# A change to a kernel

A Trainium2 kernel in raw Bass. Each change is traced through the code before it is run; then its result is given, and at the end why.

## The inputs

From the reference program:

~~~python
D_MODEL = 1024
BATCH = 1
SEQ = 256
DEPTH = 1
D_MIX = 1024
HG_HEADS = 4
HG_KDIM = 128
HG_VDIM = 128
HG_WIDTH = HG_HEADS * HG_VDIM
HG_CHUNK = 64
SW_HEADS = 4
SW_HDIM = 64
SW_WIDTH = SW_HEADS * SW_HDIM
SW_PATTERNS = ((128, 1), (512, 4), (2048, 16))
SW_BLOCK = 128
RK_HEADS = 4
RK_HDIM = 64
RK_WIDTH = RK_HEADS * RK_HDIM
RK_DECAY_LORA = 64
RK_AAA_LORA = 64
RK_MV_LORA = 32
RK_GATE_LORA = 128
RK_GN_EPS = 64e-5
HG_IN = 4 * HG_WIDTH
SW_IN = 3 * SW_WIDTH
RK_IN = 3 * RK_WIDTH + RK_DECAY_LORA + RK_AAA_LORA + RK_GATE_LORA
N_IN = HG_IN + SW_IN + RK_IN
D_FF = 2816
CONV_W = 3
PLE_DIM = 256
NORM_EPS = 1e-6
MEM_LEN = 256
EPS = 1e-6
NEG_INF = -1e30
CONV_WIDTH = 512
CONV_KERNEL = 31
NSA_HEADS = 8
HEAD_DIM = 64
NSA_WIDTH = NSA_HEADS * HEAD_DIM
NSA_KV_GROUPS = 2
HEADS_PER_GROUP = NSA_HEADS // NSA_KV_GROUPS
KV_WIDTH = NSA_KV_GROUPS * HEAD_DIM
MIX_WIDTH = CONV_WIDTH + NSA_WIDTH
ROT_DIM = HEAD_DIM // 4
ROPE_THETA = 500000.0
CMP_BLOCK = 32
CMP_STRIDE = 16
def setup_inputs(seed=0):
    out = dict(first_inputs(seed))
    for name, value in second_inputs(seed + 1).items():
        if name != "x":
            out[name + "_2"] = value
    return out
def setup_inputs(seed=0):
    import zlib
    import numpy as np
    out = dict(_drawn_inputs(seed))
    spreads = {}
    factors = {'norm_mix_g': 3.71,
     'norm_ffn_g': 4.109,
     'norm_ple_g': 8.0,
     'final_norm_g': 2.787,
     'hgrn_gnorm_g': 7.196,
     'rwkv_w2': 8.0,
     'rwkv_a0': 4.623,
     'rwkv_a2': 5.119,
     'rwkv_k_k': 6.656,
     'rwkv_k_a': 4.307,
     'rwkv_ln_w': 8.0,
     'rwkv_ln_b': 8.0,
     'ffn_conv_b': 4.439,
     'mix_norm_g_2': 5.917,
     'conv_dw_b_2': 3.35,
     'conv_ln_g_2': 6.249,
     'conv_ln_b_2': 7.512,
     'cmp_pos_2': 8.0,
     'cmp_b1_2': 8.0,
     'cmp_b2_2': 8.0,
     'mem_q_norm_g_2': 8.0,
     'mem_kv_norm_g_2': 8.0,
     'peer_norm_g_2': 8.0,
     'peer_w_q_2': 4.173,
     'peer_sub_keys_2': 4.145,
     'peer_u_2': 4.582,
     'peer_v_2': 4.157,
     'final_norm_g_2': 2.823}
    for name, (base, spread) in spreads.items():
        noise = np.random.default_rng([zlib.crc32(name.encode()), seed]).standard_normal(out[name].shape)
        drawn = base * np.exp(spread * noise) if base else spread * noise
        out[name] = jnp.asarray(drawn.astype(out[name].dtype))
    for name, factor in factors.items():
        out[name] = (out[name] * factor).astype(out[name].dtype)
    return out
~~~

## The kernel

This version passes the check below. Parts that the changes do not touch are left out, as marked.

~~~python
import concourse.bass as bass
import numpy as np
from concourse import mybir
from contextlib import ExitStack
F32 = mybir.dt.float32
F32R = mybir.dt.float32r
BF16 = mybir.dt.bfloat16
I32 = mybir.dt.int32
U32 = mybir.dt.uint32
ALU = mybir.AluOpType
ACT = mybir.ActivationFunctionType
AX = mybir.AxisListType
P = 128
T = 256
TT = T // P
D = 1024
KD = D // P
CW = 512
UNIT = 1024
UNITS = 4
EPS = 1e-6
# ... lines 22 to 30 left out
CONV_K, CONV_T = 31, 4
CONV_PE = 20
NSA_H, NSA_G, NSA_D = 8, 2, 64
CMP_B, CMP_S = 32, 16
N_CMP = (T - CMP_B) // CMP_S + 1
ROPE_HALF = 8
ROPE_THETA = 500000.0
MEM_H = 4
PEER_H, PEER_K, PEER_TOP = 8, 128, 16
N_RET = PEER_H * PEER_TOP
LEVELS = 6
MASKS = LEVELS + 5
# ... lines 43 to 48 stand in the diff
                "rrmmmhhrrmmrrrddddhdrdhrrhddrhhrddhhhhddhhhddhdrhddhhhrrhhhhrhhhrdhhdhdddddhhhhddhdddhhddddrdrddddhd"
                "drhrdrdrdhdhrddddhrhrddddhddddrdrdddhrrrrhddrddhdrhrhhrhrdhddddddrddddhddddddddrddddddddrrdddddrdddd"
                "ddddddddddddrhm")
MEMORY_ORDER = ("dddnddddndddndndddddddaaddabbdddaabddabdddbaddbdaddaabeebbbedffeddddfddeddfddddddfedddfeeffddeeffddddddd"
                "dddddddddddddddddddddabef")
BY_HALVES = ((0, 0), (0, 1), (1, 0), (1, 1), (0, 2), (0, 3), (1, 2), (1, 3))
LAST_QUARTER_LAST = ((0, 0), (0, 1), (1, 0), (1, 1), (0, 2), (1, 2), (0, 3), (1, 3))
MIXERS_2_ORDER = ("nnddnddddddqnnddnddddnqddnddddddddddddddddddddddddkkcqqdddkdddddddddqdkkqdddddddddqtddkkkdddddcckqkd"
                  "dddkkdqkkkctkqkdddccqkckqdqkdtdtkkdctdqqttttttdcktktddtqdctttttctkdddtcddqqktkttdtdkqdcdddcqtttttkdq"
                  "ctdcqtttkcttkkcctcccqqddttckddcqkkqttttkccctctttqttqqcktttdtqttttttddddttdcttccccccccdktckdqddddddkc"
                  "qdqcccckccqdcddddccdkkckqttqcddddkddckccqqqkcckktqcqcq")
STREAM = {}
# ... lines 61 to 66 left out
N_CHUNKS = _at
def columns_plan():
    plan, at = {}, 0
    for name, n in (("norm_mix_g", 8), ("norm_ffn_g", 8), ("norm_ple_g", 8), ("rwkv_mu", 8), ("rwkv_w0", 2),
# ... lines 71 to 74 left out
                    ("peer_norm_g_2", 8), ("final_norm_g", 8), ("eps", 1), ("gn_eps", 1), ("one", 1)):
# ... lines 76 to 80 left out
def shape_constants():
# ... lines 82 to 84 left out
    first = []
# ... lines 86 to 89 left out
    first.append(np.eye(P))
    same = i[:, None] // RK_C == i[None] // RK_C
    first.append(same & (i[:, None] < i[None]))
    first.append(same & (i[:, None] <= i[None]))
    first.append(i[:, None] // RK_N == i[None] // RK_N)
    first.append(from_left_to_right(RK_C))
    first.append(np.broadcast_to(np.arange(D) % HG_C != 0, (P, D)))
# ... lines 97 to 102 left out
    first.append(np.stack([i < RK_N, i >= RK_N], 1))
# ... lines 104 to 107 left out
    second.append(np.broadcast_to(inv, (P, ROPE_HALF)))
    join = lambda parts: np.ascontiguousarray(np.concatenate([np.asarray(a, np.float32) for a in parts], 1))
    return join(always), join(first), join(second)
CONSTS = shape_constants()
class Lane:
# ... lines 113 to 117 left out
    def wait(self, *needs):
        for need in needs:
            if need is None or need[1] <= 0:
                continue
            sem, value = need
            if self.known.get(id(sem), 0) < value:
                self.known[id(sem)] = value
                self.steps.append(lambda e, sem=sem, value=value: e.wait_ge(sem, value))
    def do(self, f, *needs, own=None):
        self.wait(*needs)
        if self.chained if own is None else own:
            self.wait(self.now())
        self.n += 1
        self.last[self.strand] = self.n
        self.steps.append(lambda e: f(e).then_inc(self.sem, 1))
        return self.now()
    def quiet(self, f, *needs):
        self.wait(*needs)
        self.steps.append(f)
# ... lines 137 to 139 left out
class Banks:
    def __init__(self, pairs):
        self.pairs, self.free, self.strand = pairs, [()] * (2 * len(pairs)), "main"
        self.turn = {"main": 0}
        self.range = {"main": (4, 4)}
    def take(self, n=1):
        lo, count = self.range[self.strand]
        turn = self.turn[self.strand]
        if n == 2 and turn % 2:
            turn += 1
        at = lo + turn % count
        self.turn[self.strand] = turn + n
        needs = [x for b in range(at, at + n) for x in self.free[b]]
        return at, self.pairs[at // 2][:, at % 2 * 512:(at % 2 + n) * 512], needs
    def release(self, at, n, *tokens):
        for b in range(at, at + n):
            self.free[b] = tokens
def build(nc, stream, cols, rows, consts0, consts1, consts2, x, mem, positions, small_w, cmp_w1, cmp_w2, peer_keys, p_t, out):
    ctx = ExitStack()
    with ctx:
        def sb(name, shape, dt=F32):
            return ctx.enter_context(nc.sbuf_tensor(name, shape, dt))
        def sem(name):
            return ctx.enter_context(nc.semaphore(name))
        raw = [sb(f"raw{i}", [P, UNIT]) for i in range(UNITS)]
# ... lines 165 to 169 left out
        xn = sb("xn", [P, TT, D])
        col = sb("col", [P, N_COLS])
        row = sb("row", [P, D])
        ident_iota = sb("ident_iota", [P, 2 * P])
        picks = sb("picks", [P, 3, T])
        ss = sb("ss", [P, 40])
        ident, iota = ident_iota[:, 0:P], ident_iota[:, P:2 * P]
# ... lines 177 to 179 left out
        banks = Banks([ps_chunk[0][:, :], ps_chunk[1][:, :], misc[:, 0:1024], misc[:, 1024:2048]])
        s_w = [sem(f"s_w{i}") for i in range(UNITS)]
        s_hi1, s_hi = sem("s_hi1"), sem("s_hi")
        s_lo1, s_lo = sem("s_lo1"), sem("s_lo")
# ... lines 184 to 192 left out
        def c(name, i=0, n=1):
            return col[:, COLS[name][0] + i:COLS[name][0] + i + n]
        def r(plan, name):
            at, n = plan[name]
            return row[:, at:at + n]
        memory_of = ExitStack()
        places = {}
        def phase(name, *tensors):
            memory_of.close()
            for key, shape, dt in tensors:
                places[key] = memory_of.enter_context(nc.sbuf_tensor(f"{name}_{key}", shape, dt))
# ... lines 204 to 223 left out
        def mm(out, lhsT, rhs, start=True, stop=True):
            return lambda e: e.matmul(out, lhsT, rhs, start=start, stop=stop, skip_group_check=True)
        def interleave(until=None, **strands):
            live = [name for name in strands if name not in through]
            for name in live:
                if name not in rows_at:
                    banks.range[name], banks.turn[name], rows_at[name] = strands[name][:2], 0, 0
# ... lines 231 to 236 left out
            while live and until not in through:
                for name in list(live):
                    switch(name)
                    for _ in range(strands[name][3]):
                        if name in live and next(strands[name][2], "end") == "end":
                            live.remove(name)
                            through.append(name)
# ... lines 244 to 246 left out
        def weave(order, **strands):
            for name, (lo, n, _) in strands.items():
                banks.range[name], banks.turn[name], rows_at[name] = (lo, n), 0, 0
# ... lines 250 to 267 left out
                lane.strand = "main"
                lane.last["main"] = lane.n
        through = []
        rows_at = {"main": 0}
        def rows_from(base):
            moved, rows_at[banks.strand] = base != rows_at[banks.strand], base
            return pe.now() if moved else None
        sent = {}
        def load(name, dst, src, *needs):
            if name not in sent:
                sent[name] = [sem("s_load_" + name), 0]
            group = sent[name]
            group[1] += 16
# ... lines 281 to 293 stand in the diff
                    e.wait_ge(s_lo1, i * UNITS + (q + 1 - UNITS))
                    e.wait_ge(s_lo, i * UNITS + (q + 1 - UNITS))
                    put(q, i * UNITS + q)
        sp.wait(*have_x)
        sp.steps.append(feed)
        def over_chunks(lane, first, count, body):
            def run(e):
                n, end = first, first + count
                while n < end and (n == first or n % 2):
                    body(e, n % 2, n, n // 2)
                    n += 1
                pairs = (end - n) // 2
# ... lines 306 to 313 left out
            lane.steps.append(run)
        widths = {STREAM["w_in token"][0] + 2: RK_H * RK_N, STREAM["w_in_2 token"][0] + 1: 280}
        def split_hi(e, q, n, width=CW):
            e.wait_ge(s_w[q], n * 16 + 16)
            for part, used_up, made in ((0, s_use1, s_hi1), (1, s_use, s_hi)):
                if not isinstance(n, int) or UNITS * n + q >= 2:
                    e.wait_ge(used_up, n * UNITS + (q - 1))
                s = slice(part * CW, part * CW + width)
                e.activation(w_hi[q % 2][:, s], raw[q][:, s], ACT.Copy).then_inc(made, 1)
        def split_lo(e, q, n, parts=(0, 1), width=CW):
            for part, high, made in [((0, s_hi1, s_lo1), (1, s_hi, s_lo))[i] for i in parts]:
                e.wait_ge(high, n * UNITS + (q + 1))
                s = slice(part * CW, part * CW + width)
                e.tensor_tensor(w_lo[q % 2][:, s], raw[q][:, s], w_hi[q % 2][:, s].bitcast(F32),
                                ALU.subtract).then_inc(made, 1)
        halves_of_unit = ((0, s_lo1, s_use1), (1, s_lo, s_use))
        split_ahead = [1]
        def split_chunks(first, count, act_hooks=(), dve_hooks=(), more=0, ahead=2, act_lead={}, dve_lead={}):
            begin = split_ahead[0]
            split_ahead[0] = ahead
            for lane, split, hooks, lead in ((act, split_hi, act_hooks, act_lead), (dve, split_lo, dve_hooks, dve_lead)):
# ... lines 335 to 352 left out
                def run(e, body=body, split=split, hooks=hooks):
# ... lines 354 to 356 left out
                    if pairs > 2:
                        for _ in range(2):
# ... lines 359 to 377 left out
                lane.steps.append(run)
            chunk_at[0] = first + count
        def product3(e, o, stationary, moving, start, stop, low_x=None):
            for i, (a, b) in enumerate(((0, 0), (1, 0), (0, 1)) if low_x is None else ((0, 0), (0, 1), (1, 0))):
                if i == 2 and low_x is not None:
# ... lines 383 to 400 left out
        def multiply(name, token_major, by_k=(), between=None):
# ... lines 402 to 404 left out
            def first_two(e, slot, n):
# ... lines 406 to 412 left out
                for o, w in units:
                    for part, _, used_up in halves_of_unit:
# ... lines 415 to 465 left out
        def woven_split(u, second=True):
# ... lines 467 to 470 left out
            act.quiet(lambda e: split_hi(e, u % UNITS, u // UNITS, width))
            pool.quiet(lambda e: split_lo(e, u % UNITS, u // UNITS, (0,), width))
            if second:
                dve.quiet(lambda e: split_lo(e, u % UNITS, u // UNITS, (1,), width))
        def woven_products(u, n, q, part, some, token_major, ps, left, x_made=None, tile_end=False):
            width = widths.get(n, CW)
            w = (w_hi[u % 2], w_lo[u % 2])
            _, made, used_up = halves_of_unit[part]
# ... lines 479 to 501 left out
            pe.quiet(run)
        def woven_first_two(u, ps, left, by_k, i):
# ... lines 504 to 517 left out
            pe.quiet(high if i < 4 else low)
        def woven_first_halves(u, ps, left, by_k, i):
# ... lines 520 to 537 left out
            pe.quiet((high((0,), (0, 1, 2, 3)), high((1,), (0, 1, 2, 3)), high((0, 1), (4, 5)), high((0, 1), (6, 7)),
                      low(0, 0), low(0, 1), low(1, 0), low(1, 1))[i])
        def dense(first, count, token_major, evac, *needs, by_k=(), pairs=1, func=lambda n: ACT.Copy, midway=None,
# ... lines 541 to 547 left out
            def evacuate(u):
                n, q = divmod(u, UNITS)
                width = widths.get(n, CW)
                for b in ((0, 1) if token_major and q == UNITS - 1 else (q // 2,) if not token_major and q % 2 else ()):
                    s = slice(b * CW, b * CW + width)
# ... lines 553 to 565 left out
                    if scale is None:
                        act.quiet(run)
                    elif token_major:
                        act.quiet(lambda e, run=run, b=b: run(e, scale=scale[0](b)), *scale[1])
                    else:
                        dve.quiet(by_token, *scale[1])
                        if func(n) != ACT.Copy:
                            scaled_at[0] += 1
                            act.quiet(in_place)
# ... lines 575 to 593 left out
            for u in units:
# ... lines 595 to 603 left out
                while scale is not None and u % UNITS == UNITS - 1 and not scale[1]:
# ... lines 605 to 634 left out
        PART, BIAS, ROOT, INV = 0, 4, 6, 8
        diagonal = picks[:, 0, :].rearrange("p (t n) -> p t n", t=TT)
        s_part, s_sum = sem("s_part"), sem("s_sum_h")
        parts_made, sums_made = [0], [0]
        def square(t, cols, at, *needs):
            return act.do(lambda e: e.activation(xn[:, t, cols], h[:, t, cols], ACT.Square, accum_out=ss[:, at:at + 1]),
                          *needs, own=False)
        def prepare_root():
            act.quiet(lambda e: e.activation(ss[:, 15:16], c("one"), ACT.Sqrt))
        def inverse_root(squared, bias, *needs, scale=1.0 / D):
            made = []
            for t in range(TT):
                root = act.do(lambda e, t=t: e.activation(ss[:, ROOT + t:ROOT + t + 1], ss[:, 2 + t:3 + t], ACT.Sqrt,
                                                          scale=scale, bias=bias(t)), squared[t](), *needs, own=False)
                dve.do(lambda e, t=t: e.reciprocal(ss[:, INV + t:INV + t + 1], ss[:, ROOT + t:ROOT + t + 1]), root)
                made.append(dve.do(lambda e, t=t: e.tensor_scalar(diagonal[:, t, :], ident, ss[:, INV + t:INV + t + 1],
                                                                  None, ALU.mult)))
            return made
        def keep_warm(n):
            at, ps, free = banks.take()
            pe.wait(*free)
            for _ in range(n):
# ... lines 657 to 673 stand in the diff
                by_k += into_x(taken[b][1][:, i * T:(i + 1) * T], k, gain, [turned[b]] + [by_k[k - 2][1] for _ in range(i)])
                if i:
                    banks.release(taken[b][0], 1, by_k[k][1])
            return by_k
        class HalfOfX:
            def __init__(self, src, k0, gain):
                self.src, self.k0, self.gain = src, k0, gain
                kept, banks.strand = banks.strand, "main"
                self.taken = [banks.take() for _ in range(2)]
                banks.strand = kept
                self.high, self.low, self.turned = {}, {}, {}
            def place(self, k):
                b, i = (k - self.k0) % 2, (k - self.k0) // 2
                return b, self.taken[b][1][:, i * T:(i + 1) * T]
            def tiles(self):
                return [self.k0 + i for i in range(4)]
            def turn(self, *ready):
                for t in range(TT):
                    for k in (self.k0, self.k0 + 2, self.k0 + 1, self.k0 + 3):
                        b, o = self.place(k)
                        self.turned[b] = pe.do(lambda e, k=k, t=t, o=o: e.transpose(
                            o[:, t * P:(t + 1) * P], self.src[:, t, k * P:(k + 1) * P], ident),
                            ready[t], *self.taken[b][2])
            def turned_by(self, s_done, s_ready):
                free = [need for b in range(2) for need in self.taken[b][2]]
                def between(e):
                    for sem, value in free:
                        e.wait_ge(sem, value)
                    for t in range(TT):
                        e.wait_ge(s_ready[t], 1)
                        for k in (self.k0, self.k0 + 2, self.k0 + 1, self.k0 + 3):
                            b, o = self.place(k)
                            last = e.transpose(o[:, t * P:(t + 1) * P], self.src[:, t, k * P:(k + 1) * P], ident)
                    last.then_inc(s_done, 1)
                self.turned = {b: (s_done, 1) for b in range(2)}
                return between
            def highs(self):
                for k in self.tiles():
                    b, o = self.place(k)
                    self.high[k] = act.do(lambda e, k=k, o=o: e.activation(x_hi[:, k, :], o, ACT.Copy, scale=self.gain(k)),
                                          self.turned[b], own=False)
            def lows(self, *some):
                for k in some or self.tiles():
                    b, o = self.place(k)
                    self.low[k] = dve.do(lambda e, k=k, o=o: e.scalar_tensor_tensor(
                        out=x_lo[:, k, :], in0=o, scalar=self.gain(k), in1=x_hi[:, k, :].bitcast(F32),
                        op0=ALU.mult, op1=ALU.subtract), self.high[self.k0 + 2 + b], own=False)
                    if k >= self.k0 + 2:
                        banks.release(self.taken[b][0], 1, self.low[k])
# ... lines 723 to 728 left out
        def squares_of_tile(t, at, *needs, scratch=None):
            return act.do(lambda e: e.activation(xn[:, t, :] if scratch is None else scratch, h[:, t, :], ACT.Square,
                                                 accum_out=ss[:, at + t:at + t + 1]), *needs, own=False)
        def turn(srcs, needs, evac, rows_out=P, banks_n=1):
            at, ps, free = banks.take(banks_n)
            for i, s in enumerate(srcs):
                done = pe.do(lambda e, i=i, s=s: e.transpose(ps[0:rows_out, i * P:(i + 1) * P], s, ident),
                             *needs, *free)
            tokens = evac(ps[0:rows_out, 0:len(srcs) * P], done)
            banks.release(at, banks_n, *tokens)
            return tokens
        def into_x(src, k, gain, needs):
            pieces = [src[:, i * T:(i + 1) * T] for i in range(src.shape[1] // T)]
            high = [act.do(lambda e, i=i, piece=piece: e.activation(x_hi[:, k + i, :], piece, ACT.Copy, scale=gain(k + i)),
                           *needs, own=False) for i, piece in enumerate(pieces)]
            return [(high[i], dve.do(lambda e, i=i, piece=piece: e.scalar_tensor_tensor(
                out=x_lo[:, k + i, :], in0=piece, scalar=gain(k + i), in1=x_hi[:, k + i, :].bitcast(F32),
                op0=ALU.mult, op1=ALU.subtract), high[-1], own=False)) for i, piece in enumerate(pieces)]
        def feature_major(src, gain, needs, k0=0, tiles=KD):
            by_k = []
            for b in range(tiles // 2):
                pieces = [src[:, t, k * P:(k + 1) * P] for k in (2 * b, 2 * b + 1) for t in range(TT)]
                def evac(ps, done, b=b):
                    by_k.extend(into_x(ps, k0 + 2 * b, gain, [done]))
                    return (by_k[-1][1],)
                turn(pieces, needs, evac)
            return by_k
        def copy_evac(lane, dst):
            def evac(ps, done):
                if lane is act:
# ... lines 759 to 761 left out
        def softmax_from_psum(products, heads, length, scale, gate, weights, needs, stats):
            n = -(-heads * length // 512)
            at, ps, free = banks.take(n)
# ... lines 765 to 768 left out
            dve.do(lambda e: e.tensor_reduce(top, s, AX.X, ALU.max), done)
            v = dve.do(lambda e: e.tensor_scalar(top, top, scale, -1.0, ALU.mult, ALU.mult))
            yield
            for hd in range(heads):
                a = act.do(lambda e, hd=hd: e.activation(weights[:, hd, :], s[:, hd, :], ACT.Exp, bias=top[:, hd:hd + 1],
                                                         scale=scale, accum_out=den[:, hd:hd + 1]), v, own=False)
            banks.release(at, n, a)
            yield
            v = dve.do(lambda e: e.reciprocal(den, den), a)
            if gate is not None:
# ... lines 779 to 781 left out
        def softmax(products, heads, length, scale, add, mult, gate, weights, needs, stats):
            n = -(-heads * length // 512)
            at, ps, free = banks.take(n)
# ... lines 785 to 790 left out
            banks.release(at, n, read)
            top, den = stats[:, 0:heads], stats[:, heads:2 * heads]
            wide = lambda a: a.unsqueeze(2).broadcast_to([P, heads, length])
            v = dve.do(lambda e: e.tensor_reduce(top, weights, AX.X, ALU.max))
# ... lines 795 to 799 left out
            if mult is not None:
                dve.do(lambda e: e.tensor_tensor(weights, weights,
                                                 mult.unsqueeze(1).broadcast_to([P, heads, length]), ALU.mult))
            dve.do(lambda e: e.tensor_reduce(den, weights, AX.X, ALU.add))
            dve.do(lambda e: e.reciprocal(den, den))
            if gate is not None:
                dve.do(lambda e: e.tensor_tensor(den, den, gate, ALU.mult))
            return dve.do(lambda e: e.tensor_tensor(weights, weights, wide(den), ALU.mult))
        def add_projection(name, by_k=()):
            first, count = multiply(name, True, by_k)
            tile = tiles_made[0]
            parts, sums = parts_made[0], sums_made[0]
            parts_made[0], sums_made[0] = parts + TT, sums + TT
            def add(e, slot, m):
# ... lines 814 to 818 left out
                e.wait_ge(s_part, parts + TT)
                e.tensor_scalar(ss[:, BIAS:BIAS + TT], ss[:, PART:PART + TT], 1.0 / D, EPS, ALU.mult, ALU.add)
# ... lines 821 to 826 left out
            def first_squares(e, slot, m):
                if m == first:
                    e.wait_ge(s_ev, first + 1)
                    for t in range(TT):
                        e.activation(xn[:, t, 0:CW], h[:, t, 0:CW], ACT.Square,
                                     accum_out=ss[:, PART + t:PART + t + 1]).then_inc(s_part, 1)
                    e.activation(ss[:, 15:16], c("one"), ACT.Sqrt)
            split_chunks(first, count, act_hooks=(None, first_squares), dve_hooks=(add,), ahead=1)
            return [(s_sum, sums + t + 1) for t in range(TT)]
        def woven_projection(name, order, x_parts, needs, gain=None, turn_at=(0, 0)):
            first, _ = STREAM[name]
# ... lines 838 to 840 left out
            parts, sums = parts_made[0], sums_made[0]
            parts_made[0], sums_made[0] = parts + (TT if gain is None else 0), sums + TT
# ... lines 843 to 846 left out
            def first_squares(e):
                e.wait_ge(s_ev, first + 1)
                for t in range(TT):
                    e.activation(xn[:, t, 0:CW], h[:, t, 0:CW], ACT.Square,
                                 accum_out=ss[:, PART + t:PART + t + 1]).then_inc(s_part, 1)
            def second_half(e):
                if gain is None:
                    e.wait_ge(s_part, parts + TT)
                    e.tensor_scalar(ss[:, BIAS:BIAS + TT], ss[:, PART:PART + TT], 1.0 / D, EPS, ALU.mult, ALU.add)
                for t in range(TT):
# ... lines 857 to 859 left out
                    if gain is not None and t == 0:
                        split_lo(e, 0, first + 2, (1,))
                e.wait_ge(s_sum, sums + TT)
                e.sem_inc(s_ev, 1)
            for i, (chunk, q) in enumerate(order):
# ... lines 865 to 867 left out
                for part, some in ((0, 0), (1, 0), (0, 1), (1, 1)) if last else ((0, 0), (0, 1), (1, 0), (1, 1)):
# ... lines 869 to 877 left out
                    if (part, some) == (0, 0):
                        if i == end_0:
                            dve.wait(*needs)
                            dve.quiet(first_half)
                        woven_split(u + 1, not last)
                        if i == end_0 and gain is None:
                            act.quiet(first_squares)
                        if last and gain is None:
                            prepare_root()
                    if last and (part, some) == turn_at and gain is not None:
                        ends_of[name] = [(lane.sem, lane.n) for lane in work]
                        half = HalfOfX(h, 0, gain)
                        half.turn((s_ev, first + 1), (s_ev, first + 1))
# ... lines 891 to 894 left out
            dve.quiet(second_half)
            if gain is None:
                dve.quiet(lambda e: split_lo(e, 0, first + 2, (1,)))
# ... lines 898 to 900 left out
        def part_of_x(src, first_q, count, t, x_parts):
# ... lines 902 to 906 left out
            made_x = turn([src[:, t, k * P:(k + 1) * P] for k in range(2 * count)], [dve.now()], evac)
# ... lines 908 to 917 left out
        def split_second():
            if split_ahead[0] == 1:
                dve.wait((s_lo1, UNITS * chunk_at[0] + 1))
                for lane, split in ((act, split_hi), (dve, split_lo)):
                    lane.quiet(lambda e, split=split, n=chunk_at[0]: split(e, 1, n))
                split_ahead[0] = 2
        def second_unit():
            assert split_ahead[0] == 1
            n, split_ahead[0] = chunk_at[0], 2
            def second_low():
                dve.wait((s_lo1, UNITS * n + 1))
                dve.quiet(lambda e: split_lo(e, 1, n))
            return lambda: act.quiet(lambda e: split_hi(e, 1, n)), second_low
        def normed_x(gain, added, *bias_made, warm=6):
            keep_warm(warm)
            squared = [lambda t=t: square(t, slice(CW, D), 2 + t, added[t]) for t in range(TT)]
            diagonals = inverse_root(squared, half_bias, *bias_made)
            split_second()
            return scaled_x(h, gain, diagonals)
        Z = cut(8, 1024)
        k1 = cut(consts1.shape[1])
        masks = k1[:, 0:MASKS * P].rearrange("p (m n) -> p m n", m=MASKS)
        strict, inclusive, head_ones = masks[:, 7, :], masks[:, 8, :], masks[:, 9, :]
        restart = k1[:, MASKS * P:MASKS * P + D]
        sw_held = k1[:, MASKS * P + D:MASKS * P + D + 512].rearrange("p (t n) -> p t n", t=TT)
        sw_add = k1[:, MASKS * P + D + 512:MASKS * P + D + 1024].rearrange("p (t n) -> p t n", t=TT)
# ... lines 944 to 963 stand in the diff
        zq, zf = Z[:, 2, :], Z[:, 3, :]
        zb = Z[:, 4, :].rearrange("p (k t) -> p k t", t=T)
        zi, zg = (Z[:, n, :].rearrange("p (t n) -> p t n", t=TT) for n in (5, 6))
        zv = Z[:, 7, :].rearrange("p (t n) -> p t n", t=TT)
        base = used[0]
        def hgrn():
            K, LF, B, KL = cut(D), cut(D), cut(D), cut(D)
            S = cut(8, P)
            EL = cut(16)
            E, QL = zf, LF
            QE = QL
            KT, O = (a.rearrange("p (t n) -> p t n", t=TT) for a in (K, E))
# ... lines 976 to 980 left out
            a = act.do(lambda e: e.activation(LF, LF, ACT.Ln, bias=c("one")))
# ... lines 982 to 988 left out
            for level in range(-1, LEVELS):
# ... lines 990 to 1009 left out
                at, ps, free = banks.take(2)
                for i in range(8):
                    lo = i * P
                    done = pe.do(mm(ps[:, lo:lo + P], k_l[:, lo:lo + P], q_l[:, lo:lo + P]), v, act.now(), *free)
# ... lines 1014 to 1017 left out
                banks.release(at, 2, v)
# ... lines 1019 to 1030 left out
            for t in range(TT):
                turn([KL[:, hd * T + t * P:hd * T + (t + 1) * P] for hd in range(HG_H)], [v],
                     copy_evac(act, KT[:, t, :]))
            yield from evacuated(6, pe)
            for t in range(TT):
                yield
                at, ps, free = banks.take()
                for hd in range(HG_H):
                    done = pe.do(mm(ps[:, hd * P:(hd + 1) * P], S[:, 2 * hd + t, :], zi[:, t, hd * P:(hd + 1) * P]),
# ... lines 1040 to 1042 left out
                banks.release(at, 1, a)
            dve.do(lambda e: e.memset(state, 0.0))
            for n in range(T // HG_C):
                t, lo = n // 2, HG_C * (n % 2)
                if n:
                    yield
                    at, ps, free = banks.take()
                    for hd in range(HG_H):
                        done = pe.do(mm(ps[lo:lo + HG_C, hd * P:(hd + 1) * P],
# ... lines 1052 to 1056 left out
                    banks.release(at, 1, v)
                if n < T // HG_C - 1:
                    yield
                    at, ps, free = banks.take()
                    for hd in range(HG_H):
                        done = pe.do(mm(ps[:, hd * P:(hd + 1) * P], KT[lo:lo + HG_C, t, hd * P:(hd + 1) * P],
# ... lines 1063 to 1069 left out
                    banks.release(at, 1, v)
# ... lines 1071 to 1076 left out
            v = dve.do(lambda e: e.tensor_reduce(EL[:, 0:8], KL.rearrange("p (a b) -> p a b", b=P), AX.X, ALU.add))
            yield
            a = act.do(lambda e: e.activation(EL[:, 8:16], EL[:, 0:8], ACT.Sqrt, scale=1.0 / P, bias=c("eps")), v)
            dve.do(lambda e: e.reciprocal(EL[:, 0:8], EL[:, 8:16]), a)
# ... lines 1081 to 1085 left out
        def windows():
# ... lines 1087 to 1095 left out
            for t in range(TT):
                length = (t + 1) * P
                def products(ps, needs, t=t, length=length):
                    for hd in (0, 2, 1, 3):
                        j, lo = hd // 2, SW_D * (hd % 2)
                        done = pe.do(mm(ps[:, hd * length:(hd + 1) * length], zb[lo:lo + SW_D, j, t * P:(t + 1) * P],
# ... lines 1102 to 1106 left out
                for k in range(t + 1):
                    turn([w[:, hd, k * P:(k + 1) * P] for hd in range(SW_H)], [v], copy_evac(act, PT[:, k, :]))
                yield
                at, ps, free = banks.take()
                for hd in range(SW_H):
                    for k in range(t + 1):
                        done = pe.do(mm(ps[:, hd * SW_D:(hd + 1) * SW_D], PT[:, k, hd * P:(hd + 1) * P],
# ... lines 1114 to 1116 left out
                banks.release(at, 1, v)
        def rwkv():
            two = lambda: cut(512)
            A, LW, B, KK, PX, AB, KB, R, K2, X1, X2, X3 = (two() for _ in range(12))
            G = cut(TT, T)
            S0 = cut(2, P)
            U, RH = picks[:, 2, :], cut(T)
            EL, BS = cut(8), cut(8)
            MT, NT, RAT, RKT, Y1, ML = (cut(8, P) for _ in range(6))
# ... lines 1126 to 1130 left out
            place = lambda hd, t: (hd % 2) * 4 + (hd // 2) * 2 + t
# ... lines 1132 to 1149 left out
            at, ps, free = banks.take(2)
            for j in range(2):
                pe.do(mm(ps[:, j * T:(j + 1) * T], wa[0:64, j * P:(j + 1) * P], th[0:64, :]), a, *free)
            for j in range(2):
                done = pe.do(mm(ps[:, 512 + j * T:512 + (j + 1) * T], wa[64:128, j * P:(j + 1) * P], CM[64:128, 6, :]))
            for j in range(2):
                act.do(lambda e, j=j, ps=ps: e.activation(LW[:, j * T:(j + 1) * T], ps[:, j * T:(j + 1) * T], ACT.Sigmoid,
                                                   bias=c("rwkv_w0", j)), done)
                yield
                a = act.do(lambda e, j=j, ps=ps: e.activation(A[:, j * T:(j + 1) * T], ps[:, 512 + j * T:512 + (j + 1) * T],
                                                       ACT.Sigmoid, bias=c("rwkv_a0", j)))
            banks.release(at, 2, a)
            gate_at, gps, free = banks.take()
            for t in range(TT):
                gdone = pe.do(mm(gps[:, t * T:(t + 1) * T], sg[:, t * P:(t + 1) * P], g2), *free)
            g_tok = act.do(lambda e: e.activation(flat(G), gps, ACT.Copy), gdone)
            banks.release(gate_at, 1, g_tok)
# ... lines 1167 to 1169 left out
            in_front = slice(0, RK_C // 2)
# ... lines 1171 to 1177 left out
            for j in range(2):
                s = slice(j * T, (j + 1) * T)
# ... lines 1180 to 1183 left out
            at, ps, free = banks.take()
            done = pe.do(mm(ps, head_ones, X2), v, *free)
            yield
            a = act.do(lambda e, ps=ps: e.activation(X2, ps, ACT.Sqrt), done)
            banks.release(at, 1, a)
            dve.do(lambda e: e.tensor_scalar(X2, X2, 1e-12, None, ALU.max), a)
            dve.do(lambda e: e.reciprocal(X2, X2))
            dve.do(lambda e: e.tensor_tensor(KK, KK, X2, ALU.mult))
            for j in range(2):
                s = slice(j * T, (j + 1) * T)
# ... lines 1194 to 1209 left out
            for src, dst in ((flat(vv), VT), (AB, ABT), (KB, KBT)):
                turn([src[:, j * T + t * P:j * T + (t + 1) * P] for t in range(TT) for j in range(2)], [v],
                     copy_evac(act, flat(dst)))
            turned = act.now()
            for j in range(2):
                s = slice(j * T, (j + 1) * T)
# ... lines 1216 to 1219 left out
            at, ps, free = banks.take()
            for t in range(TT):
                for j in range(2):
                    lo = t * 4 + 2 * j
                    done = pe.do(mm(ps[:, lo:lo + 2], X2[:, j * T + t * P:j * T + (t + 1) * P], head_pick), v, *free)
            yield
            v = dve.do(lambda e, ps=ps: e.tensor_copy(BS, ps[:, 0:8]), done)
            banks.release(at, 1, v)
            first_chunks_read.extend([v, pe.now()])
            for dst, left, right, mask in ((MT, AB, PX, strict), (NT, KB, PX, strict), (RAT, AB, R, inclusive),
                                           (RKT, KB, R, inclusive)):
                yield
                at, ps, free = banks.take(2)
                for hd in range(RK_H):
                    j, lo = hd // 2, RK_N * (hd % 2)
                    for t in range(TT):
                        s = slice(j * T + t * P, j * T + (t + 1) * P)
                        i = place(hd, t)
                        done = pe.do(mm(ps[:, i * P:(i + 1) * P], left[lo:lo + RK_N, s], right[lo:lo + RK_N, s]), *free)
# ... lines 1239 to 1242 left out
                banks.release(at, 2, v)
            eye4 = ident.unsqueeze(1).broadcast_to([P, 4, P])
            halves = [slice(0, 4), slice(4, 8)]
# ... lines 1246 to 1250 left out
            for half in halves:
                at, ps, free = banks.take()
                for i in range(4):
                    done = pe.do(mm(ps[:, i * P:(i + 1) * P], ML[:, half, :][:, i, :], ident), masked, *free)
# ... lines 1255 to 1257 left out
                banks.release(at, 1, v)
# ... lines 1259 to 1262 left out
            for level in range(1, LEVELS + 1):
                yield
                copied = []
                for h2, half in enumerate(halves):
                    at, ps, free = banks.take()
                    for i in range(4):
                        done = pe.do(mm(ps[:, i * P:(i + 1) * P], ML[:, half, :][:, i, :], MX[:, half, :][:, i, :]),
                                     masked, updated[h2], *free)
                    copied.append(act.do(lambda e, ps=ps, half=half: e.activation(flat(Y1[:, half, :]), ps, ACT.Copy),
# ... lines 1272 to 1384 left out
        kv = nc.dram_tensor("memory_kv", [4, P, UNIT], F32, kind="Internal").ap()
        s_kv = [sem(f"s_kv{slot}") for slot in range(2)]
        tokens_turned, first_chunks_read = [], []
        def dense_chunks():
# ... lines 1389 to 1399 left out
            for first, token_major in ((k_first, False), (v_first, True)):
                for n in (first, first + 1):
                    act.wait(*first_chunks_read, *[(s_kv[n % 2], 16)] * (n > k_first + 1))
                    yield from dense(n, 1, token_major, lambda n: Z[:, n % 2, :], *tokens_turned)
                    act.quiet(lambda e, n=n: e.dma_start(kv[n - k_first], Z[:, n % 2, :]).then_inc(s_kv[n % 2], 16),
# ... lines 1405 to 1430 left out
        for lane in work:
# ... lines 1432 to 1509 left out
        def ffn_down(GT_hi, GT_lo, s_gl, first, count, into_p):
# ... lines 1511 to 1543 left out
            dve.quiet(lambda e: e.sem_inc(s_ev, count), sums[1][-1])
# ... lines 1545 to 1548 left out
        def ple_and_norm(added):
# ... lines 1550 to 1575 left out
            def own_root(e):
                e.wait_ge(s_own_square, TT)
                e.activation(over_root, ss[:, 2:4], ACT.Sqrt, scale=1.0 / D, bias=c("eps")).then_inc(s_own_root, 1)
            def own_inverse(e):
                e.wait_ge(s_own_root, 1)
                e.reciprocal(inverse, over_root).then_inc(s_inverse, 1)
# ... lines 1582 to 1601 left out
            def first_gains(e, slot, m):
                if m == first:
                    cols = halves[0]
                    for t in range(TT):
                        e.wait_ge(s_ple_sum[t], 1)
                        e.tensor_tensor(xn[:, t, cols], h[:, t, cols], row[:, cols], ALU.mult).then_inc(s_gain, 1)
# ... lines 1608 to 1641 left out
            act.quiet(lambda e: e.sem_inc(s_ev, 1), gate_made[1])
# ... lines 1643 to 1651 left out
        def own_norm(*turned):
            act.wait(*turned)
            dve.wait(*turned)
            at = ss[:, 16:18]
            sums = dve.do(lambda e: e.tensor_tensor(at, at, ss[:, PART:PART + TT], ALU.add))
            root = act.do(lambda e: e.activation(at, at, ACT.Sqrt, scale=1.0 / D, bias=c("eps")), sums)
# ... lines 1658 to 1661 left out
        def mixers_2():
            other_x = HalfOfX(h, 4, both_gains)
            t = BothHalves(next_x, other_x)
            inverse, over_root, bias = ss[:, 38:40], ss[:, 6:8], ss[:, 4:6]
# ... lines 1666 to 1684 left out
            def norm():
# ... lines 1686 to 1704 left out
                for t in range(TT):
                    root = act.do(lambda e, t=t: e.activation(over_root[:, t:t + 1], ss[:, 2 + t:3 + t], ACT.Sqrt,
# ... lines 1707 to 1745 left out
        def conv_module(Z2, first, x_parts):
            pad = CONV_K - 1
            U = cut(CONV_T, T + pad)
# ... lines 1749 to 1751 left out
            diagonals = [cut(2, half, side), cut(2, half, side)]
# ... lines 1753 to 1801 left out
            def taps_by_dve():
                for j in range(CONV_PE, CONV_K):
                    for k in range(CONV_T):
# ... lines 1805 to 1807 left out
                        tap, src = taps[:, k, j:j + 1], U[:, k, j:j + T]
# ... lines 1809 to 1812 left out
                        else:
                            sums = dve.do(lambda e, k=k, tap=tap, src=src: e.scalar_tensor_tensor(
# ... lines 1815 to 1822 left out
            def layer_norm(ready):
# ... lines 1824 to 1842 left out
                for b in range(2):
                    def evac(ps, done, b=b):
                        for i in range(2):
                            k = 2 * b + i
                            last = act.do(lambda e, k=k, i=i: e.activation(
                                SF[:, k * T:(k + 1) * T], ps[:, i * T:(i + 1) * T], ACT.Silu, scale=c("conv_ln_g_2", k),
                                bias=c("conv_ln_b_2", k)), done, own=False)
# ... lines 1850 to 1856 left out
        def nsa(Z2, first, causal, seen, seen_add, inv, pos_raw, cmpw1, cmpw2, begin, x_parts):
# ... lines 1858 to 1936 left out
            def keys():
# ... lines 1938 to 1940 left out
                X = spare[:, 2048:3008].rearrange("p (a m n) -> p a m n", a=2, m=16)
# ... lines 1942 to 1981 left out
                for kv in range(2):
                    a = act.do(lambda e, kv=kv, ps=ps: e.activation(
                        HD[:, kv * 30:kv * 30 + 30], ps[:, kv * 30:kv * 30 + 30], ACT.Gelu_apprx_tanh,
                        bias=c("cmp_b1_2", kv)), done)
# ... lines 1986 to 2262 left out
        early = nc.dram_tensor("early_rows", [EARLY, P, T], F32, kind="Internal").ap()
# ... lines 2264 to 2268 left out
        def u_products(e, b, w, u, tiles, part):
            _, made, used_up = halves_of_unit[part]
# ... lines 2271 to 2290 left out
        def fetch(e, q, c=0):
            i = c * 4 + q
            src = early[i, :, :] if isinstance(i, int) else early[bass.ds(i, 1), :, :].rearrange("a p n -> p (a n)")
            e.dma_start(gel[(q + 2) % 4], src).then_inc(s_back[q % 4], 16)
# ... lines 2295 to 2327 left out
        def peer_gates():
# ... lines 2329 to 2381 left out
            def tensor_gates(e):
                def row(c, q, part):
# ... lines 2384 to 2391 left out
            def activation_gates(e):
                def row(c, q, part):
# ... lines 2394 to 2408 left out
        def peer_experts():
# ... lines 2410 to 2522 left out
            gain, hg = xn[:, 0, :], [raw[2 + t][:, :] for t in range(TT)]
            halves = [slice(0, CW), slice(CW, D)]
            dve.wait(have_gain, *[(s_w[2 + t], 16 * (first + count)) for t in range(TT)])
            act.wait((s_own, P))
            squared = []
            for half, done in ((0, s_use1), (1, s_use)):
                dve.wait((done, u0 + 2 * rest + 2))
                added = [dve.do(lambda e, t=t, half=half: e.tensor_tensor(
# ... lines 2531 to 2549 left out
            for t in range(TT):
                sp_out[0] += 16
                act.quiet(lambda e, t=t: e.dma_start(out[t * P:(t + 1) * P, :], hg[t]).then_inc(s_out, 16), scaled[t])
# ... lines 2553 to 2555 left out
        for lane in work:
# ... lines 2557 to 2564 left out
        with nc.Block() as block:
            @block.sync
            def _(e):
                sp.emit(e)
            @block.tensor
            def _(e):
                pe.emit(e)
            @block.vector
            def _(e):
                dve.emit(e)
            @block.scalar
            def _(e):
                act.emit(e)
            @block.gpsimd
            def _(e):
# ... lines 2580 to 2589 left out
def lay_out(a):
# ... lines 2591 to 2593 left out
    parts = {}
# ... lines 2595 to 2610 left out
    stream = np.zeros((UNITS * N_CHUNKS, P, UNIT), np.float32)
    for name, (first, count) in STREAM.items():
# ... lines 2613 to 2624 left out
        at, n = COLS[name]
        cols[:, at:at + n] = value
    tiles = lambda v: v.reshape(-1, P).T
    for name, (at, n) in COLS.items():
# ... lines 2629 to 2640 left out
    for name, (at, n) in ROWS_1.items():
# ... lines 2642 to 2666 left out
~~~

## The check

Each version is built for the chip and then run in the instruction-level simulator with its race detector on. The run must end, and the outputs must be finite and agree with the reference within bounds. A version can fail by a data race, a semaphore race, a deadlock, NaN or inf, wrong values, a read of memory that it has not written, or a refusal by the build. The simulator fills memory that was never written with NaN and refuses most reads of bytes that still belong to an earlier tile.

## Change 1, to the kernel above

~~~diff
--- before.py
+++ after.py
@@ -43,6 +43,7 @@
 EARLY_SELECT, EARLY_GATES = 36, 32
 EARLY = EARLY_SELECT + EARLY_GATES
 EXP_AT = 20
+WARM = 12
 SUMS = ((0, 1, 16, 0), (1, 1, 8, 16), (2, 2, 8, 24), (4, 4, 4, 40), (8, 8, 1, 56))
 MIXERS_ORDER = ("ddddddddddddddddddddddddddmmddddddddddddrrrddddddrrrddmrddddmrdddddrddddddrrdddddddddhhdrdrhdrddhrrd"
                 "dhddhdrdhmdhdddddrhdhhdrhrrhddrddddhdrhhrdddhhdddrdhddhdddhrrdhdddhrhdddhhddhdhddrddrhddhhdrdddrhhdr"
@@ -281,13 +282,14 @@
             act.quiet(lambda e: e.dma_start(dst, src).then_inc(group[0], 16), *needs)
             return tuple(group)
         have_x = [load(f"x{t}", h[:, t, :], x[t * P:(t + 1) * P, :]) for t in range(TT)]
-        load("first", ident_iota[:, :], consts0)
+        have_ident = load("ident", ident_iota[:, :], consts0)
+        act.quiet(lambda e: e.dma_start(raw[0][:, :], stream[0, :, :]).then_inc(s_w[0], 16))
         have_first = load("first", col[:, :], cols)
         def feed(e):
             def put(q, u):
                 src = stream[u, :, :] if isinstance(u, int) else stream[bass.ds(u, 1), :, :].rearrange("a p n -> p (a n)")
                 e.dma_start(raw[q][:, :], src).then_inc(s_w[q], 16)
-            for q in range(UNITS):
+            for q in range(1, UNITS):
                 put(q, q)
             with e.Fori(1, chunk_at[0]) as i:
                 for q in range(UNITS):
@@ -657,17 +659,17 @@
                 pe.quiet(mm(ps[:, 0:P], ident, ident))
             banks.release(at, 1)
         half_bias = lambda t: ss[:, BIAS + t:BIAS + t + 1]
-        def scaled_x(src, gain, diagonals):
+        def scaled_x(src, gain, diagonals, by_tile=False):
             taken = [banks.take() for _ in range(KD // 2)]
             place = lambda k: (2 * (k // 4) + k % 2, k // 2 % 2)
             turned = [None] * KD
-            for k0 in (0, 4):
-                for t in range(TT):
-                    for k in (k0, k0 + 2, k0 + 1, k0 + 3):
-                        b, i = place(k)
-                        _, ps, free = taken[b]
-                        turned[b] = pe.do(mm(ps[:, (2 * i + t) * P:(2 * i + t + 1) * P], src[:, t, k * P:(k + 1) * P],
-                                             diagonal[:, t, :]), diagonals[t], *free)
+            in_turn = [(k0, t) for k0 in (0, 4) for t in range(TT)]
+            for k0, t in sorted(in_turn, key=lambda turn: turn[1]) if by_tile else in_turn:
+                for k in (k0, k0 + 2, k0 + 1, k0 + 3):
+                    b, i = place(k)
+                    _, ps, free = taken[b]
+                    turned[b] = pe.do(mm(ps[:, (2 * i + t) * P:(2 * i + t + 1) * P], src[:, t, k * P:(k + 1) * P],
+                                         diagonal[:, t, :]), diagonals[t], *free)
             by_k = []
             for k in range(KD):
                 b, i = place(k)
@@ -944,20 +946,37 @@
         head_pick = k1[:, MASKS * P + D + 1024:MASKS * P + D + 1026]
         mixed = xn
         lora = cut(2 * T)
-        dve.wait(have_first)
-        act.wait(have_first)
-        pe.wait(have_first)
-        keep_warm(18)
-        prepare_root()
-        squared = [lambda t=t: square(t, slice(0, D), 2 + t, have_x[t]) for t in range(TT)]
-        diagonals = inverse_root(squared, lambda t: c("eps"))
-        pe.wait(*have_x)
-        for lane, parts in ((act, None), (pool, (0,)), (dve, (1,))):
-            for q in range(2):
-                lane.quiet((lambda e, q=q: split_hi(e, q, 0)) if parts is None else
-                           (lambda e, q=q, parts=parts: split_lo(e, q, 0, parts)))
+        first_eps = ss[:, 14:15]
+        ones = row[:, 0:CW // 2].bitcast(BF16)
+        dve.do(lambda e: e.memset(first_eps, EPS))
+        filled = dve.do(lambda e: e.memset(row[:, 0:CW // 2], 1.0))
+        at, warm_bank, _ = banks.take()
+        for _ in range(WARM):
+            warmed = pe.do(mm(warm_bank[:, 0:CW], ones[:, 0:P], ones), filled)
+        banks.release(at, 1)
+        act.quiet(lambda e: e.activation(ss[:, 15:16], first_eps, ACT.Sqrt), filled)
+        def first_root(t, squared):
+            return act.do(lambda e: e.activation(ss[:, ROOT + t:ROOT + t + 1], ss[:, 2 + t:3 + t], ACT.Sqrt,
+                                                 scale=1.0 / D, bias=first_eps), squared)
+        def first_diagonal(t, root):
+            dve.do(lambda e: e.reciprocal(ss[:, INV + t:INV + t + 1], ss[:, ROOT + t:ROOT + t + 1]), root)
+            return dve.do(lambda e: e.tensor_scalar(diagonal[:, t, :], ident, ss[:, INV + t:INV + t + 1], None, ALU.mult),
+                          have_ident)
+        root = first_root(0, square(0, slice(0, D), 2, have_x[0]))
+        dve.do(lambda e: e.tensor_tensor(xn[:, 1, :], h[:, 1, :], h[:, 1, :], ALU.mult), have_x[1])
+        diagonals = [first_diagonal(0, root)]
+        squared = dve.do(lambda e: e.tensor_reduce(ss[:, 3:4], xn[:, 1, :], AX.X, ALU.add))
+        act.quiet(lambda e: split_hi(e, 0, 0))
+        diagonals.append(first_diagonal(1, first_root(1, squared)))
+        act.quiet(lambda e: split_hi(e, 1, 0))
+        for q in range(2):
+            pool.quiet(lambda e, q=q: split_lo(e, q, 0, (0,)))
+            dve.quiet(lambda e, q=q: split_lo(e, q, 0, (1,)))
+        pe.wait(have_ident, *have_x)
+        for lane in (act, dve):
+            lane.wait(have_first)
         split_up_to[0] = 2
-        turned = scaled_x(h, lambda k: c("norm_mix_g", k), diagonals)
+        turned = scaled_x(h, lambda k: c("norm_mix_g", k), diagonals, by_tile=True)
         have_tokens = load("memory", h[:, :, :], mem.rearrange("(t p) n -> p t n", p=P), pe.now())
         turned_last = turned[-1]
         zc = Z[:, 0:2, :].rearrange("p c (k t) -> p (c k) t", t=T)
~~~

### Trace

1. Hunks in order.
- `WARM = 12` is a new constant.
- The loads: `ident_iota` moves to its own semaphore `s_load_ident`. An ACT-queue DMA fills `raw[0]` and raises `s_w[0]`. `feed` now starts with units 1 to 3.
- `scaled_x` gains `by_tile`, which reorders the PE writes into four banks.
- The prologue: DVE memsets `ss[:, 14:15]` and `row[:, 0:256]`. Twelve bf16 matmuls go into one bank. Tile 0 is squared on ACT and tile 1 on DVE, and the roots, diagonals and splits are interleaved. The waits on `have_first` move later.

2. Load counts. Before, `first` carried two DMAs and `have_first` was 32. Now `have_ident = (s_load_ident, 16)` and `have_first = (s_load_first, 16)`, with one DMA behind each. Both are the full count of their DMAs, so no partial landing can satisfy either. The semaphores are separate, so the two DMAs in flight cannot fill each other's count.

3. `s_w[0]`. Does a second issuing queue make its wait ambiguous? ACT's DMA brings it to 16. SP's first loop trip, i = 1 and q = 0, waits `s_lo1 >= 4 + (0+1-4) = 1` and `s_lo >= 1`, then issues `put(0, 4)`, which brings it to 32. `s_lo1 = 1` comes from Pool's `split_lo(e, 0, 0, (0,))` after `s_hi1 >= 1`; `s_lo = 1` comes from DVE after `s_hi >= 1`. Both high parts follow ACT's `e.wait_ge(s_w[0], 16)`. The second increment is therefore issued only after the first wait has passed, and `raw[0]` has been read by then. A middle trip, i = 2, waits for 5 and issues unit 8. The last trip, i = N_CHUNKS-1 if `chunk_at[0]` is N_CHUNKS, keeps the same relation. Units 1 to 3 still come once each from SP. There is neither a missing nor a doubled unit.

4. The memsets and `ones`. `row[:, 0:CW // 2]` is 256 fp32, 1024 bytes, and viewed as bf16 it is 512 elements. 1.0 is 0x3F800000, so the halves read as 0 and 1.0 and are finite. `ones[:, 0:P]` is [128, 128], the moving operand is [128, 512], and the output is 512 fp32, one 2 KiB bank. Both SBUF operands are bf16 and the output is fp32 in PSUM, which is legal. `filled` is the second DVE token, and the first matmul waits for it, so nothing unwritten is read. Whether the AP's `bitcast` accepts a width change is not shown by the F32R uses; the shape divides evenly.

5. Who overwrites `row` later? Its load is in left-out lines. Any ACT DMA placed after `have_tokens` follows `pe.now()`, whose PE token comes after all twelve warm matmuls, and those follow the memset. The printed lines show no `row` load before that point.

6. PSUM. The main strand has range (4, 4). The warm take gives bank 4. The four takes in `scaled_x` then give 5, 6, 7, 4. `banks.release(at, 1)` leaves no tokens, so is bank 4 rewritten unsafely? Both writers are full-array matmuls on PE; the Trainium skill's TensorE page states that matmuls start and complete in program order. No reader of the warm result exists.

7. `by_tile`. The order by hand is (k0, t) = (0,0), (4,0), (0,1), (4,1). In trip (0,0), k = 0, 2 write bank index 0 and k = 1, 3 write index 1. In trip (4,0), indices 2 and 3 are written. In (0,1), k = 2 makes the last write to index 0 and k = 3 the last to index 1. In (4,1), k = 6 and 7 finish indices 2 and 3. `turned[b]` is overwritten each time and ends at the true last writer. Does a `start=True` harm the neighbour's data in the same bank? The PSUM page says that flag clears bits, not data, and each slice is produced by one matmul with nothing to accumulate. The column formula `(2 * i + t) * P` is unchanged.

8. Tile 0 statistics. ACT squares `h[:, 0, :]` after `have_x[0]` and writes `ss[:, 2:3]`. `first_root` waits for that token explicitly, although it is the same engine. The bias `first_eps` was waited for through `filled` in the earlier `act.quiet`, and the lane records it as known. Its value is `EPS` = 1e-6. DVE's reciprocal waits for the root. The following `tensor_scalar` depends on the reciprocal; the lane's own wait covers it, as `inverse_root` already requires of `dve.do`, and it waits for `have_ident` as well.

9. Tile 1 statistics. DVE multiplies `h[:, 1, :]` by itself into `xn[:, 1, :]` after `have_x[1]`. The two inputs start at partition 0, so there is no quadrant mismatch. The reduction comes later under the chained wait and gives `ss[:, 3:4]`. ACT waits for that token before root 1. The mean uses `scale=1.0 / D`, so the formula is the same norm. ACT's `accum_out` touches column 2 and DVE touches column 3, so no bytes overlap.

10. Could the interleaving lock? ACT: square 0, root 0, split unit 0, root 1, split unit 1. DVE: memsets, product, diagonal 0 (needs root 0), reduction, diagonal 1 (needs root 1), low splits. Split unit 0 needs only ACT's own earlier DMA. Root 1 needs the DVE reduction, which needs root 0 only. Split unit 1 needs SP's `put(1, 1)`, which needs only `have_x`. The guard for `used_up` is off for units 0 and 1. No cycle forms.

11. Waits removed. PE lost `have_first`, but of the two loads behind it PE reads only `ident`, covered by `have_ident`. ACT and DVE read `c("norm_mix_g", k)` only after their `lane.wait(have_first)`. The old Sqrt warm-up on `c("one")` is gone, and its replacement reads `first_eps`.

12. Is `h` overwritten too early by the memory load? It waits for `pe.now()`. PE waited for both diagonals; diagonal 1 follows DVE's read of `h[:, 1, :]`, and diagonal 0 follows ACT's read of tile 0. Both new readers are ordered. The later users of `xn` as `mixed` are in left-out lines. DVE's write of `xn[:, 1, :]` precedes diagonal 1 and so every PE product.

13. Late binding. `first_eps`, `diagonal` and `row` are read inside lambdas, while `ones` and `warm_bank` are consumed at once by `mm`. `t` is a function argument. The printed lines show no rebinding of `first_eps`. Other users of `ss` column 14 are not printed.

14. Weighing. The riskiest new access is the borrowed `row`, overwritten later by a DMA. It is closed for ACT loads after `have_tokens` by that load's wait on `pe.now()`. The second queue on `s_w[0]` is closed by `s_lo1` and `s_lo`. No fault follows from the printed lines; the residual doubt is column 14, the bitcast and the unseen load. The forecast is a pass.

Verdict before the run: it passes the check (chance of passing: 84 in 100).

### Result

The version passed the check. It also gave the right result on a Trainium2 chip.

## Why change 1 passed

A near version failed with a data race:

~~~text
RaceCondition: Single-core race (core 0)
WRITE(w_lo0) without proper synchronization with prior op WRITE(w_lo0) which is DVE instruction #9, but this WRITE is only synchronized with DVE instructions through #4.
Prior Instruction I-6835 : DVE TensorTensor wait:S[s_hi]>=1 out=[dt.float32r@w_lo0_set+512:[[1024, 128], [1, 512]]] in=[dt.float32@raw0_set+512:[[1024, 128], [1, 512]], dt.float32@w_hi0_set+512:[[1024, 128], [1, 512]]] op=AluOpType.subtract  update:S[s_lo]++1
[cut]
~~~

From that version to this one (the hunks that bear on the fault; one other is left out):

~~~diff
--- before.py
+++ after.py
@@ -956,28 +956,26 @@
         banks.release(at, 1)
         act.quiet(lambda e: e.activation(ss[:, 15:16], first_eps, ACT.Sqrt), filled)
-        def square_first(t):
-            if t == 0:
-                return square(t, slice(0, D), 2, have_x[t])
-            dve.do(lambda e: e.tensor_tensor(xn[:, t, :], h[:, t, :], h[:, t, :], ALU.mult), have_x[t])
-            return dve.do(lambda e: e.tensor_reduce(ss[:, 2 + t:3 + t], xn[:, t, :], AX.X, ALU.add))
-        halves_of_weights = ((act, None), (pool, (0,)), (dve, (1,)))
-        def split_first(q):
-            for lane, parts in halves_of_weights:
-                lane.quiet((lambda e: split_hi(e, q, 0)) if parts is None else (lambda e: split_lo(e, q, 0, parts)))
-        diagonals = []
-        squared = [square_first(t) for t in (1, 0)][::-1]
-        for t in range(TT):
-            root = act.do(lambda e, t=t: e.activation(ss[:, ROOT + t:ROOT + t + 1], ss[:, 2 + t:3 + t], ACT.Sqrt,
-                                                      scale=1.0 / D, bias=first_eps), squared[t], own=t == 0)
-            dve.do(lambda e, t=t: e.reciprocal(ss[:, INV + t:INV + t + 1], ss[:, ROOT + t:ROOT + t + 1]), root)
-            diagonals.append(dve.do(lambda e, t=t: e.tensor_scalar(diagonal[:, t, :], ident, ss[:, INV + t:INV + t + 1],
-                                                                   None, ALU.mult), have_ident))
+        def first_root(t, squared):
+            return act.do(lambda e: e.activation(ss[:, ROOT + t:ROOT + t + 1], ss[:, 2 + t:3 + t], ACT.Sqrt,
+                                                 scale=1.0 / D, bias=first_eps), squared)
+        def first_diagonal(t, root):
+            dve.do(lambda e: e.reciprocal(ss[:, INV + t:INV + t + 1], ss[:, ROOT + t:ROOT + t + 1]), root)
+            return dve.do(lambda e: e.tensor_scalar(diagonal[:, t, :], ident, ss[:, INV + t:INV + t + 1], None, ALU.mult),
+                          have_ident)
+        root = first_root(0, square(0, slice(0, D), 2, have_x[0]))
+        dve.do(lambda e: e.tensor_tensor(xn[:, 1, :], h[:, 1, :], h[:, 1, :], ALU.mult), have_x[1])
+        diagonals = [first_diagonal(0, root)]
+        squared = dve.do(lambda e: e.tensor_reduce(ss[:, 3:4], xn[:, 1, :], AX.X, ALU.add))
+        act.quiet(lambda e: split_hi(e, 0, 0))
+        diagonals.append(first_diagonal(1, first_root(1, squared)))
+        act.quiet(lambda e: split_hi(e, 1, 0))
         for q in range(2):
-            split_first(q)
+            pool.quiet(lambda e, q=q: split_lo(e, q, 0, (0,)))
+            dve.quiet(lambda e, q=q: split_lo(e, q, 0, (1,)))
         pe.wait(have_ident, *have_x)
         for lane in (act, dve):
             lane.wait(have_first)
         split_up_to[0] = 2
-        turned = scaled_x(h, lambda k: c("norm_mix_g", k), diagonals)
+        turned = scaled_x(h, lambda k: c("norm_mix_g", k), diagonals, by_tile=True)
         have_tokens = load("memory", h[:, :, :], mem.rearrange("(t p) n -> p t n", p=P), pe.now())
         turned_last = turned[-1]
~~~

The easiest place to break was handing the first low splits to two engines. `Lane.quiet` stores a function that runs only at emit, so a captured loop variable is read late. The passing version writes the part as a literal: `pool.quiet(lambda e, q=q: split_lo(e, q, 0, (0,)))` and, for DVE, `(1,)`, with `q` bound as a default. Pool writes columns 0 to 511 and raises `s_lo1`; DVE writes 512 to 1023 and raises `s_lo`.

The near version's `split_first` looped `for lane, parts in halves_of_weights` and stored `(lambda e: split_lo(e, q, 0, parts))`. At emit, `parts` was `(1,)` for both engines, while `q` was a safe argument. Pool therefore also wrote `w_lo0` from 512. The message fits: the prior write is DVE #9 at `w_lo0_set+512`. Counting gives two memsets, product, reduction (#4), four diagonal operations, then that split (#9). The unnamed second writer is likely Pool. It waits for `s_hi` from ACT, whose root 1 waited for #4, hence "only synchronized with DVE instructions through #4". No printed line of that build raises `s_lo1` for these two units, so the feed's wait was at risk too (not run). The deciding rule comes from the code and Python's late binding.

The trace in hindsight. The forecast was right, but the decisive capture was not tested. Step 3 read Pool's part as `(0,)` correctly; step 13 on late binding lists other names and skips `q` and the part.

Step 10, "which needs root 0 only", is false: the reduction is also behind `have_x[1]` and, through diagonal 0, `have_ident`. No cycle results.

Step 12, "precedes diagonal 1 and so every PE product", is a false inference: the eight tile-0 products wait for `diagonals[0]` only. The `xn` write is DVE #3 and diagonal 0 is #5, so the order holds.

Steps 8 and 9 rest on the left-out `Lane` setup for chaining; step 5 on unseen `row` loads. The pass settles the bitcast, `ss` column 14 and the `row` load for this version.

To carry over. When a change stores lambdas for later emission, check every captured loop variable, above all one that selects the half or semaphore of an engine: it must be a literal, a default or an argument that does not change afterwards.
